# A change to a kernel

A Trainium2 kernel in Tile. Each change is traced through the code before it is run; then its result is given, and at the end why.

## The inputs

From the reference program:

~~~python
D_MODEL = 1024
BATCH = 1
SEQ = 256
DEPTH = 1
CHUNK = 64
N_META = 16
BLOCK = math.gcd(N_META, CHUNK)
N_MIXERS = 2
N_LAYERS_A = (DEPTH + N_MIXERS - 1) // N_MIXERS
N_LAYERS_B = DEPTH // N_MIXERS
EPS = 1e-6
D_FF = 2816
A_HEADS = 8
A_DK = D_MODEL // 2 // A_HEADS
A_DV = D_MODEL // A_HEADS
A_CONV = 4
A_QK = A_HEADS * A_DK
A_V = A_HEADS * A_DV
A_COLS = 2 * A_QK + 2 * A_V + 2 * A_HEADS
B_HEADS = 8
B_DK = 128
B_DV = D_MODEL // B_HEADS
B_F = B_HEADS * B_DK
B_I = B_HEADS * B_DV
B_COLS = 2 * B_F + 2 * B_I
DEPTH_2 = 2
N_A_LAYERS = DEPTH_2 // 2
N_B_LAYERS = DEPTH_2 - N_A_LAYERS
NEG_INF = -1e30
GDN_QK_HEADS = 8
GDN_V_HEADS = 16
GDN_HEAD_DIM = 128
GDN_QK_DIM = GDN_QK_HEADS * GDN_HEAD_DIM
GDN_V_DIM = GDN_V_HEADS * GDN_HEAD_DIM
GDN_CONV_DIM = 2 * GDN_QK_DIM + GDN_V_DIM
GDN_IN_DIM = GDN_CONV_DIM + GDN_V_DIM + 2 * GDN_V_HEADS
GDN_CONV_WIDTH = 4
GDN_CHUNK = 64
SWA_Q_HEADS = 16
SWA_KV_HEADS = 4
SWA_GROUP = SWA_Q_HEADS // SWA_KV_HEADS
SWA_WINDOW = 128
def setup_inputs(seed=0):
    out = dict(first_inputs(seed))
    for name, value in second_inputs(seed + 1).items():
        if name != "x":
            out[name + "_2"] = value
    return out
def setup_inputs(seed=0):
    import zlib
    import numpy as np
    out = dict(_drawn_inputs(seed))
    spreads = {}
    factors = {'a_conv_b': 3.451,
     'a_norm_w_2': 4.205,
     'a_out_norm_w_2': 6.774,
     'kv_norm_w_2': 8.0,
     'b_norm_w_2': 8.0,
     'b_sinks_2': 197.091,
     'ffn_norm_w_2': 4.184,
     'ffn_conv_b_2': 4.063,
     'final_norm_w_2': 22.533,
     'rel_bias_table_2': 3.201}
    for name, (base, spread) in spreads.items():
        noise = np.random.default_rng([zlib.crc32(name.encode()), seed]).standard_normal(out[name].shape)
        drawn = base * np.exp(spread * noise) if base else spread * noise
        out[name] = jnp.asarray(drawn.astype(out[name].dtype))
    for name, factor in factors.items():
        out[name] = (out[name] * factor).astype(out[name].dtype)
    return out
~~~

## The kernel

This version passes the check below. Parts that the changes do not touch are left out, as marked.

~~~python
import math
from contextlib import ExitStack, contextmanager
import numpy as np
import concourse.bass as bass
import concourse.tile as tile
from concourse import mybir
from concourse._compat import with_exitstack
F32 = mybir.dt.float32
F32R = mybir.dt.float32r
I32 = mybir.dt.int32
AF = mybir.ActivationFunctionType
ALU = mybir.AluOpType
AX = mybir.AxisListType
PSUM = bass.MemoryType.PSUM
DRAM = bass.MemoryType.DRAM
D = 1024
KD = 8
NM = 16
SEQ = 256
TT = NM + SEQ
KF = 22
EPS = 1e-6
NEG = -1e30
G_COL = 0
AC_W = 96
AC_B = AC_W + 32
GC_W = AC_B + 8
FC_W = GC_W + 128
FC_B = FC_W + 2 * 132
WO_C = FC_B + 88
NCOL = WO_C + 1
LOOK = 3
K_ID = 0
K_TRI = 128
K_ML = 256
K_GD = 512
K_LV = 640
NKC = K_LV + 64
class Weave:
    def __init__(self, pe):
        self.pe, self.now = pe, 0.0
        self.done, self.fillers, self.chains, self.active, self.delayed = set(), [], [], [], []
    def mark(self, *name):
        self.done.add(name)
    def later(self, gen, lat):
        self.delayed.append([self.now + lat, gen])
    def step(self):
        while self.fillers:
            try:
                r = next(self.fillers[0])
            except StopIteration:
                self.fillers.pop(0)
                return True
            if r is None:
                self.now += self.pe
                return True
            return False
        return False
    def advance(self, c, pool):
        try:
            cost, lat = next(c[1])
            self.now += cost
            c[0] = self.now + lat
        except StopIteration:
            pool.remove(c)
    def need(self, name):
        while name not in self.done:
            ready = [c for c in self.delayed if c[0] <= self.now]
            if ready:
                self.advance(ready[0], self.delayed)
            elif not self.step():
                self.now = min(c[0] for c in self.delayed)
    def run(self, conc):
        while self.chains or self.active or self.delayed or self.fillers:
            for c in list(self.chains):
                if len(self.active) < conc and all(d in self.done for d in c[0]):
                    self.active.append([self.now, c[1]])
                    self.chains.remove(c)
            pick = None
            for pool in (self.delayed, self.active):
                for c in pool:
                    if pick is None and c[0] <= self.now:
                        pick = (c, pool)
            if pick is not None:
                self.advance(*pick)
            elif not self.step():
                wait = [c[0] for c in self.delayed + self.active]
                self.now = min(wait) if wait else self.now
@with_exitstack
def stack_kernel(ctx, tc, w, xt, cols, rows, gw, baw, rel, kc, kb, out, dbg=None, stop=None):
    nc = tc.nc
    V, S, P_, T_ = nc.vector, nc.scalar, nc.gpsimd, nc.tensor
    const = ctx.enter_context(tc.tile_pool(name="const", bufs=1))
    wraw = ctx.enter_context(tc.tile_pool(name="wraw", bufs=4))
    wspl = ctx.enter_context(tc.tile_pool(name="wspl", bufs=5))
    act_p = ctx.enter_context(tc.tile_pool(name="act", bufs=1))
    wk = ctx.enter_context(tc.tile_pool(name="wk", bufs=2))
    sm = ctx.enter_context(tc.tile_pool(name="sm", bufs=2))
    pp = ctx.enter_context(tc.tile_pool(name="pp", bufs=1, space=PSUM))
    rot = [0]
    def ps_mm(tag=None):
        if tag is None:
            rot[0] += 1
            tag = "st" if rot[0] % 3 == 0 else "mm"
        return pp.tile([128, 512], F32, name=tag, tag=tag, bufs=2 if tag == "st" else 4)
    def ps_ax():
        return pp.tile([128, 512], F32, name="ax", tag="ax", bufs=2)
    state = {"next": 0, "half": {}, "extra": None, "end": 0}
    NH = 2 * w.shape[0]
    def in_extra(u):
        return state["extra"] is not None and u < state["end"] and u % 8 in (1, 4, 7)
    def load_half(u, raw=None):
        if raw is None:
            raw = wraw.tile([128, 1024], F32, name="raw", tag="raw")
            nc.sync.dma_start(out=raw, in_=w[u // 2, :, (u % 2) * 1024:(u % 2) * 1024 + 1024])
        pool = state["extra"] if in_extra(u) else wspl
        hi = pool.tile([128, 1024], F32R, name="whi", tag="whi")
        lo = pool.tile([128, 1024], F32R, name="wlo", tag="wlo")
# ... lines 119 to 125 left out
    def more_weights(first, tiles):
        with tc.tile_pool(name="wx", bufs=3) as pool:
            state["extra"], state["end"] = pool, (first + tiles) // 8
            yield
            state["extra"] = None
    def ahead(cur, want):
        while state["next"] < NH and state["next"] <= want:
            u = state["next"]
            extra = in_extra(u)
            live = [v for v in range(cur, u) if state["half"][v][2] is (state["extra"] if extra else wspl)]
            if u > cur and len(live) >= (3 if extra else 5):
                break
            load_half(u)
            state["next"] += 1
    def wtile(base, i):
        t = base + i
        hf = t // 8
        ahead(hf, hf + LOOK)
        hi, lo, _ = state["half"][hf]
        c = (t % 8) * 128
        return hi[:, c:c + 128], lo[:, c:c + 128]
    h = act_p.tile([128, KD, TT], F32, name="h")
    xh = act_p.tile([128, KD, TT], F32R, name="xh")
    xl = act_p.tile([128, KD, TT], F32R, name="xl")
    colt = const.tile([128, NCOL], F32, name="colt")
    kct = const.tile([128, NKC], F32, name="kct")
    rowt = const.tile([128, 64], F32, name="rowt")
    nc.sync.dma_start(out=h[:, 0:2, :], in_=xt[:, 0:2, :])
    nc.scalar.dma_start(out=colt[:, 0:96], in_=cols[:, 0:96])
    raw0 = wraw.tile([128, 1024], F32, name="raw", tag="raw")
# ... lines 156 to 164 left out
    ones = const.tile([128, 128], F32, name="ones")
    V.memset(ones, 1.0)
    epsc = const.tile([128, 2], F32, name="epsc")
    V.memset(epsc[:, 0:1], EPS)
    V.memset(epsc[:, 1:2], 4.0 * EPS)
    dm0 = const.tile([128, 1], F32, name="dm0")
    S.activation(out=dm0, in_=epsc[:, 0:1], func=AF.Silu)
    def after(first, then):
        tc.add_manual_dep(then.ins, first.ins.name,
                          mybir.DependencyInfo(mybir.DependencyClass.NoSync, mybir.DependencyReason.DATA),
                          reason="order")
    lastsilu = [None]
    background = []
    def gcol(i, k):
        return colt[:, G_COL + i * 8 + k:G_COL + i * 8 + k + 1]
    def mm3(ps, wt, x, first, last):
        hi, lo = wt
        xhh, xll = x
        T_.matmul(ps, hi, xhh, start=first, stop=False)
        T_.matmul(ps, hi, xll, start=False, stop=False)
        T_.matmul(ps, lo, xhh, start=False, stop=last)
    def proj_m(base, m, kt, rhs, T, tag=None):
        ps = ps_mm(tag)[:, :T]
        for k in range(kt):
            mm3(ps, wtile(base, m * kt + k), rhs(k), k == 0, k == kt - 1)
        return ps
    def proj(base, nm, kt, rhs, T, evac, group=0, mid=None):
        m = 0
        if group:
            pss = [ps_mm()[:, :T] for _ in range(group)]
            for k in range(kt):
                xhh, xll = rhs(k)
                wts = [wtile(base, k * group + j) for j in range(group)]
                for j in range(group):
                    T_.matmul(pss[j], wts[j][0], xhh, start=(k == 0), stop=False)
                for j in range(group):
                    T_.matmul(pss[j], wts[j][1], xhh, start=False, stop=False)
                for j in range(group):
                    T_.matmul(pss[j], wts[j][0], xll, start=False, stop=(k == kt - 1))
            if mid is not None:
                mid()
            for j in range(group):
                evac(j, pss[j])
            m = group
        for m in range(m, nm):
            evac(m, proj_m(base, m, kt, rhs, T))
    def rsqrt_dve(v, n, pool):
        y = pool.tile([128, n], F32, name="rq_y")
        t = pool.tile([128, n], F32, name="rq_t")
# ... lines 214 to 223 left out
    class Norm:
        def __init__(self, T, pe=False):
            self.T = T
            self.pe = [ps_ax(), ps_ax()] if pe else None
            self.acc = wk.tile([128, TT], F32, name="acc", tag="acc", bufs=2)
            self.n = 0
        def add(self, src, warm=True):
            a = self.acc[:, :self.T]
            if self.pe is not None:
                sq = wk.tile([128, TT], F32, name="sq", tag="sq", bufs=3)
                S.activation(out=sq[:, :self.T], in_=src, func=AF.Square)
                for i in range(2):
                    T_.matmul(self.pe[i][:, 0:1], sq[:, i * 128:i * 128 + 128], ones[:, 0:1],
                              start=self.n == 0, stop=self.n == KD - 1)
                a = sq
            elif self.n == 0:
                S.activation(out=a, in_=src, func=AF.Square)
            else:
                sq = wk.tile([128, TT], F32, name="sq", tag="sq", bufs=3)
                S.activation(out=sq[:, :self.T], in_=src, func=AF.Square)
                if self.n < KD - 1:
                    V.tensor_tensor(out=a, in0=a, in1=sq[:, :self.T], op=ALU.add)
                else:
                    self.last = sq
            self.n += 1
            if self.n == 4 and warm:
                d = sm.tile([128, 1], F32, name="dmy", tag="dmy")
                S.activation(out=d, in_=a[:, 0:1], func=AF.Sqrt)
        def finish(self, half=False, act=True):
            T = self.T
# ... lines 254 to 256 left out
            sd = sm.tile([128, 3], F32, name="sd", tag="sd")
            if self.pe is not None:
                for i in range(n):
                    V.tensor_scalar(out=sd[:, i:i + 1], in0=self.pe[i][:, 0:1], scalar1=c / D, scalar2=c * EPS,
# ... lines 261 to 272 left out
            if act:
                S.activation(out=sd[:, :n], in_=sd[:, :n], func=AF.Sqrt)
                rt = sm.tile([128, 3], F32, name="rt", tag="rt", bufs=3)
# ... lines 276 to 283 left out
            rb = wk.tile([128, TT], F32, name="rb", tag="rb", bufs=2)
            S.copy(rb[:, :T], pb[:, :T])
            self.pb = pb
            return rt, rb
    def prep(k, gi, t0):
        hk = h[:, k, t0:]
        S.activation(out=xh[:, k, t0:], in_=hk, func=AF.Identity, scale=gcol(gi, k))
        V.scalar_tensor_tensor(out=xl[:, k, t0:], in0=hk, scalar=gcol(gi, k),
                               in1=xh[:, k, t0:].bitcast(F32), op0=ALU.mult, op1=ALU.subtract)
    def prep_full(k, gi, t0, rb):
        hk = h[:, k, t0:]
        T = TT - t0
        xn = wk.tile([128, TT], F32, name="xn", tag="sq", bufs=3)
        V.scalar_tensor_tensor(out=xn[:, :T], in0=hk, scalar=gcol(gi, k), in1=rb[:, :T],
                               op0=ALU.mult, op1=ALU.mult)
        S.copy(xh[:, k, t0:], xn[:, :T])
        V.tensor_tensor(out=xl[:, k, t0:], in0=xn[:, :T], in1=xh[:, k, t0:].bitcast(F32), op=ALU.subtract)
    def rescale(gi, t0, rb):
        for k in range(KD):
            prep_full(k, gi, t0, rb)
    def xrhs(t0):
        return lambda k: (xh[:, k, t0:], xl[:, k, t0:])
    def split(dh, dl, src):
        S.copy(dh, src)
        V.tensor_tensor(out=dl, in0=src, in1=dh.bitcast(F32), op=ALU.subtract)
    def done(name):
        if dbg is not None and name in dbg:
            nc.sync.dma_start(out=dbg[name], in_=h)
        return stop == name
    def down(base, kt, rhs, T, t0, post, fin, group=0):
        if post is None:
            def evac(m, ps):
                V.tensor_tensor(out=h[:, m, t0:], in0=ps, in1=h[:, m, t0:], op=ALU.add)
                fin(m)
            proj(base, KD, kt, rhs, T, evac, group)
            return
        gi, half = post
        nrm = Norm(T)
        with tc.tile_pool(name="yg", bufs=1) as yp:
            yg = yp.tile([128, KD, TT], F32, name="yg")
            def evac(m, ps):
                nrm.add(ps)
                S.activation(out=yg[:, m, :T], in_=ps, func=AF.Identity, scale=gcol(gi, m))
            proj(base, KD, kt, rhs, T, evac, group)
            _, rb = nrm.finish(half)
            for m in range(KD):
                t = wk.tile([128, TT], F32, name="t1", tag="t1", bufs=2)
# ... lines 331 to 333 left out
    def ffn(base, T, t0, rb, conv, post, fin, group=4, gi=None):
        with tc.tile_pool(name="hid", bufs=1) as hp, more_weights(base, 66 * KD):
            hh = hp.tile([128, KF, T], F32R, name="hh")
            hl = hp.tile([128, KF, T], F32R, name="hl")
            pend = {}
            def evac(m, ps):
# ... lines 340 to 342 left out
                t = wk.tile([128, TT], F32, name="fu", tag=f"fu{m % 2}", bufs=3 - m % 2)[:, :T]
                if conv is None:
                    V.tensor_tensor(out=t, in0=ps, in1=rb[:, :T], op=ALU.mult)
                else:
                    c = j + KF * (m % 2)
                    wc = lambda tap: colt[:, FC_W + conv * 132 + tap * 44 + c:FC_W + conv * 132 + tap * 44 + c + 1]
                    if m < group:
                        zr = wk.tile([128, TT], F32, name="zr", tag="sq", bufs=3)[:, :T]
# ... lines 351 to 360 left out
                else:
                    s = pend.pop(j)
                    V.tensor_tensor(out=t, in0=s, in1=t, op=ALU.mult)
                    split(hh[:, j, :], hl[:, j, :], t)
            proj(base, 2 * KF, KD, xrhs(t0), T, evac, group=group, mid=None if gi is None else lambda: rescale(gi, t0, rb))
            down(base + 2 * KF * KD, KF, lambda k: (hh[:, k, :], hl[:, k, :]), T, t0, post, fin, 2)
    base = 0
# ... lines 368 to 382 left out
    def fin(m):
        prep(m, 2, 0)
        if m == KD - 1:
            for k in range(KD):
                n1.add(h[:, k, :])
    ffn(base, TT, 0, rb, None, (1, True), fin, group=0)
    base += 66 * KD
    _, rb = n1.finish()
    if done("ffn1"):
        return
    def lnsig(x, n, pool, dep=None):
        a = pool.tile([128, n], F32, name="lg_a")
        V.scalar_tensor_tensor(out=a, in0=x, scalar=-1.0, in1=x, op0=ALU.mult, op1=ALU.max)
        e = pool.tile([128, n], F32, name="lg_e")
        ins = S.activation(out=e, in_=a, func=AF.Exp, scale=-1.0)
        if dep is not None:
            after(dep, ins)
        V.tensor_scalar(out=a, in0=e, scalar1=2.0, scalar2=None, op0=ALU.add)
        V.reciprocal(a, a)
        y = pool.tile([128, n], F32, name="lg_y")
# ... lines 403 to 410 left out
    def fin(m):
        prep(m, 4, NM)
        if m == KD - 1:
            for k in range(KD):
                n2.add(h[:, k, NM:])
    with tc.tile_pool(name="ml", bufs=1) as mp, tc.tile_pool(name="mw", bufs=2) as mq, more_weights(base, 32 * KD):
        qk = mp.tile([128, 8, TT], F32, name="qk")
        va = mp.tile([128, 3, 8, 130], F32, name="va")
        hh = mp.tile([128, 8, SEQ], F32R, name="mhh")
        hl = mp.tile([128, 8, SEQ], F32R, name="mhl")
        P_.memset(va[:, :, :, 128:130], 1.0)
        gwt = mp.tile([128, KD, 16], F32, name="gwt")
        nc.gpsimd.dma_start(out=gwt, in_=gw)
        gwh = mp.tile([128, KD, 16], F32R, name="gwh")
        gwl = mp.tile([128, KD, 16], F32R, name="gwl")
        split(gwh, gwl, gwt)
        def ev_qk(m, ps):
            c = (4, 5, 6, 7, 0, 1, 2, 3)[m]
            zr = wk.tile([128, TT], F32, name="zr", tag="fu0", bufs=3)
            V.tensor_tensor(out=zr, in0=ps, in1=rb, op=ALU.mult)
            wc = lambda tap: colt[:, AC_W + tap * 8 + c:AC_W + tap * 8 + c + 1]
            y = wk.tile([128, TT], F32, name="cy", tag="fu1", bufs=2)
            S.activation(out=y, in_=zr, func=AF.Identity, scale=wc(3), bias=colt[:, AC_B + c:AC_B + c + 1])
            for d in (1, 2, 3):
                V.scalar_tensor_tensor(out=y[:, d:], in0=zr[:, :TT - d], scalar=wc(3 - d), in1=y[:, d:],
                                       op0=ALU.mult, op1=ALU.add)
            lastsilu[0] = S.activation(out=qk[:, c, :], in_=y, func=AF.Silu)
        def ev_v(m, ps):
            vr = wk.tile([128, TT], F32, name="vr", tag="fu0", bufs=3)
            V.tensor_tensor(out=vr, in0=ps, in1=rb, op=ALU.mult)
            pt = ps_ax()
            T_.transpose(pt[:, 0:128], vr[:, NM:NM + 128], ident)
            T_.transpose(pt[:, 128:256], vr[:, NM + 128:], ident)
            T_.transpose(pt[:16, 256:384], vr[:, 0:NM], ident)
            S.copy(va[:, 1:3, m, 0:128], pt[:, 0:256].rearrange("p (a b) -> p a b", a=2))
            S.copy(va[:16, 0, m, 0:128], pt[:16, 256:384])
        proj(base, 4, KD, xrhs(0), TT, ev_v, group=4)
        def vp(m):
            ev_v(m, proj_m(base, vpos[m], KD, xrhs(0), TT))
        def kqp(m):
            ev_qk(m, proj_m(base, kqpos[m], KD, xrhs(0), TT))
# ... lines 452 to 454 left out
        g_sb = mp.tile([128, 3, 16], F32, name="g_sb")
# ... lines 456 to 458 left out
        gr = mp.tile([16, TT], F32, name="gr")
        V.tensor_tensor(out=gr, in0=psg[:16, :TT], in1=rb[:16, :], op=ALU.mult)
        kqp(0)
        vp(4)
        pgt = ps_ax()
        for i, (o, n) in enumerate(((0, 128), (NM, 128), (NM + 128, 128))):
# ... lines 465 to 467 left out
        fx = mp.tile([128, 24], F32, name="fx")
        V.tensor_copy(fx.rearrange("p (a b) -> p a b", a=3), g_sb[:, :, 8:16])
        lg = lnsig(fx, 24, mp)
        lf = mp.tile([128, 3, 8], F32, name="lf")
# ... lines 472 to 474 left out
        kqp(1)
        vp(5)
        psf = ps_ax()
        T_.matmul(psf[:16, 0:8], tri[:16, :16], lf[:16, 0, :], start=True, stop=True)
# ... lines 479 to 483 left out
        F_ = mp.tile([128, 2, 8], F32, name="F_")
        V.tensor_copy(F_, psf[:, 8:24].rearrange("p (a b) -> p a b", a=2))
        G_ = mp.tile([128, 3, 8], F32, name="G_")
# ... lines 487 to 490 left out
        kqp(2)
        vp(6)
        pst = ps_ax()
        T_.transpose(pst[:8, 0:16], G_[:16, 0, :], ident[:16, :16])
        T_.transpose(pst[:8, 16:144], G_[:, 1, :], ident)
        T_.transpose(pst[:8, 144:272], G_[:, 2, :], ident)
        gt = mp.tile([8, TT], F32, name="gt")
        V.tensor_copy(gt, pst[:8, :TT])
        mt = mp.tile([8, TT], F32, name="mt")
        V.tensor_tensor_scan(out=mt, data0=gt, data1=gt, initial=0.0, op0=ALU.max, op1=ALU.max)
        kqp(3)
        vp(7)
        psm = ps_ax()
        for i in range(2):
            T_.transpose(psm[:, i * 8:i * 8 + 8], mt[:, NM + i * 128:NM + i * 128 + 128], ident[:8, :8])
        M_ = mp.tile([128, 2, 8], F32, name="M_")
        V.tensor_copy(M_, psm[:, 0:16].rearrange("p (a b) -> p a b", a=2))
        wms, wxs, pns, ogs = {}, {}, {}, {}
        def exp_after(ins):
            after(lastsilu[0], ins)
        def sc(hd):
# ... lines 512 to 519 left out
            wx = mq.tile([128, 384], F32, name="wx", tag="wx", bufs=3)
# ... lines 521 to 525 left out
            wm = mq.tile([16, 256], F32, name="wm", tag="wm", bufs=3)
# ... lines 527 to 533 left out
        def num(hd):
# ... lines 535 to 542 left out
            dn = sm.tile([128, 2], F32, name="dn", tag="dn")
# ... lines 544 to 547 left out
            hb = mq.tile([128, 2, 128], F32, name="hb", tag="hb")
# ... lines 549 to 551 left out
        def fin_head(hd):
            hb = pns.pop(hd)
            pt = ps_ax()
            for i in range(2):
                T_.transpose(pt[:, i * 128:i * 128 + 128], hb[:, i, :], ident)
            y = mq.tile([128, 256], F32, name="my", tag="my")
            V.scalar_tensor_tensor(out=y, in0=ogs.pop(hd), scalar=1.0, in1=pt[:, 0:256], op0=ALU.add, op1=ALU.mult)
            split(hh[:, hd, :], hl[:, hd, :], y)
        def ogp(m):
            ps = proj_m(base, ogpos[m], KD, xrhs(NM), SEQ)
            t = wk.tile([128, TT], F32, name="ot", tag="fu0", bufs=3)
            V.tensor_tensor(out=t[:, :SEQ], in0=ps, in1=rb[:, NM:], op=ALU.mult)
            og = mq.tile([128, SEQ], F32, name="og", tag="og", bufs=6)
            S.activation(out=og, in_=t[:, :SEQ], func=AF.Tanh, scale=0.5)
            ogs[m] = og
# ... lines 567 to 569 left out
        em = mp.tile([128, 2, 8], F32, name="em")
# ... lines 571 to 586 left out
        base += 8 * KD
    if done("ml"):
        return
    _, rb = n2.finish()
    gdr = ctx.enter_context(tc.tile_pool(name="gdr", bufs=1, space=DRAM))
    ud = [gdr.tile([128, 16, 128], F32, name=f"ud{i}") for i in range(2)]
    xyd = [gdr.tile([128, 16, 256], F32, name=f"xyd{i}") for i in range(2)]
    def zero(i, j):
        nc.gpsimd.dma_start(out=xyd[i][:, 2 * j:2 * j + 2, :].rearrange("p a (b c) -> p (a b) c", c=128),
                            in_=ml_mask[:, 128:256].unsqueeze(1).to_broadcast([128, 4, 128]))
    background[:] = [lambda i=i, j=j: zero(i, j) for i in range(2) for j in range(8)]
    n3 = []
    def fin(m):
        prep(m, 6, NM)
        if m == 0:
            n3.append(Norm(SEQ, True))
        n3[0].add(h[:, m, NM:])
    ffn(base, SEQ, NM, rb, None, (5, True), fin)
    base += 66 * KD
    if done("ffn2"):
        return
    _, rb = n3[0].finish()
    n4 = Norm(SEQ)
    with tc.tile_pool(name="gd", bufs=1) as gp, tc.tile_pool(name="gw", bufs=2) as gq:
        def unit():
            return gp.tile([128, SEQ], F32, name="u1k", tag="u1k", bufs=54)
        def unit_r():
            return gp.tile([128, SEQ], F32R, name="u1k", tag="u1k", bufs=54)
        Vn = gp.tile([128, 2, 16, 128], F32, name="Vn")
        bat = unit()
        nc.gpsimd.dma_start(out=bat, in_=baw.rearrange("p a b -> p (a b)"))
        bah, bal = unit_r(), unit_r()
        split(bah, bal, bat)
        bah = bah.rearrange("p (a b) -> p a b", a=KD)
        bal = bal.rearrange("p (a b) -> p a b", a=KD)
        r16 = [gp.tile([128, 4, 128], F32, name=f"R16_{i}") for i in range(3)]
        for r in r16:
            P_.memset(r, 0.0)
        pss = ps_mm("mm")
        qT, kT = {}, {}
        def conv4(c, ps, scaled=True):
            if not scaled:
                zr = wk.tile([128, TT], F32, name="zr", tag="sq", bufs=3)[:, :SEQ]
                V.tensor_tensor(out=zr, in0=ps, in1=rb[:, :SEQ], op=ALU.mult)
                ps = zr
            wc = lambda tap: colt[:, GC_W + tap * 32 + c:GC_W + tap * 32 + c + 1]
            y = wk.tile([128, TT], F32, name="gy", tag="fu0", bufs=3)[:, :SEQ]
            S.activation(out=y, in_=ps, func=AF.Copy, scale=wc(3))
            for d in (1, 2, 3):
                V.scalar_tensor_tensor(out=y[:, d:], in0=ps[:, :SEQ - d], scalar=wc(3 - d), in1=y[:, d:],
                                       op0=ALU.mult, op1=ALU.add)
            return y
        fill = Weave(pe=0.32)
        def ev_qk(m, ps):
            y = conv4((m + 8) % 16, ps, m >= 4)
            dst = unit()
            (kT if m < 8 else qT)[m % 8] = dst
            lastsilu[0] = S.activation(out=dst, in_=y, func=AF.Silu)
            fill.later(sumsq(m, dst), 4.0 + (6.0 + 2.0 * m if m < 4 else 2.0))
        def sumsq(m, src):
            sq = wk.tile([128, TT], F32, name="sq", tag="sq", bufs=3)
            S.activation(out=sq[:, :SEQ], in_=src, func=AF.Square)
            yield 0.0, 2.0
            for i in range(2):
                T_.matmul(pss[:, i * 16 + m:i * 16 + m + 1], sq[:, i * 128:i * 128 + 128], ones[:, 0:1],
                          start=True, stop=True)
            fill.mark("q", m)
            yield 0.43, 0.0
        def qkp(m):
            ps = ps_mm()[:, :SEQ]
            for k in range(KD):
                mm3(ps, wtile(base, m * KD + k), xrhs(NM)(k), k == 0, k == KD - 1)
                yield
            ev_qk(m, ps)
        def vp(m):
            ps = ps_mm(None if m < 8 else "st")[:, :SEQ]
            b0 = base + (128 + m * KD if m < 8 else 192 + (2 + m) * KD)
            for k in range(KD):
                mm3(ps, wtile(b0, k), xrhs(NM)(k), k == 0, k == KD - 1)
                yield
            y = conv4(16 + m, ps)
            if m < 8:
                lastsilu[0] = S.activation(out=y, in_=y, func=AF.Silu)
            else:
                t = wk.tile([128, TT], F32, name="vs", tag="fu1", bufs=2)[:, :SEQ]
                S.activation(out=t, in_=y, func=AF.Tanh, scale=0.5)
                V.scalar_tensor_tensor(out=y, in0=t, scalar=1.0, in1=y, op0=ALU.add, op1=ALU.mult)
            if m == 7:
                fill.mark("v7")
            fill.later(vt(m, y), 4.5)
        def vt(m, y):
            while ("n",) not in fill.done:
                yield 0.0, 0.5
            pt = ps_ax()
            for i in range(2):
                T_.transpose(pt[:, i * 128:i * 128 + 128], y[:, i * 128:i * 128 + 128], ident)
            for i in range(2):
                S.activation(out=Vn[:, i, m, :], in_=pt[:, i * 128:i * 128 + 128], func=AF.Copy,
                             scale=(nk if m < 8 else nkh)[:, i, m // 2:m // 2 + 1])
            fill.mark("v", m)
            yield 0.43, 0.0
        bar = gp.tile([32, SEQ], F32, name="bar")
        bab = gp.tile([128, 2, 32], F32, name="bab")
        def gates():
            psb = ps_ax()
            for k in range(KD):
                mm3(psb[:32, :SEQ], (bah[:, k, :], bal[:, k, :]), xrhs(NM)(k), k == 0, k == KD - 1)
            S.copy(bar, psb[:32, :SEQ])
            yield 2.6, 2.0
            pbt = ps_ax()
            for i in range(2):
                T_.transpose(pbt[:, i * 32:i * 32 + 32], bar[:, i * 128:i * 128 + 128], ident[:32, :32])
            V.tensor_copy(bab, pbt[:, 0:64].rearrange("p (a b) -> p a b", a=2))
            yield 0.2, 0.0
            fill.mark("b")
        ssk = gp.tile([128, 2, 8], F32, name="ssk")
        nq2 = gp.tile([128, 2, 8], F32, name="nq2")
        nk = gp.tile([128, 2, 8], F32, name="nk")
        nkh = gp.tile([128, 2, 8], F32, name="nkh")
        rk2 = gp.tile([128, 2, 8], F32, name="rk2")
        ax_ = gp.tile([128, 2, 16], F32, name="ax_")
        ea = gp.tile([128, 16], F32, name="ea")
        gg = gp.tile([128, 2, 16], F32, name="gg")
        bt = gp.tile([128, 2, 16], F32, name="bt")
        cc = gp.tile([128, 2, 16], F32, name="cc")
        cn = gp.tile([128, 2, 16], F32, name="cn")
        gc = gp.tile([128, 2, 16], F32, name="gc")
        gx = gp.tile([128, 16], F32, name="gx")
        def ex(*args, **kw):
            after(lastsilu[0], S.activation(*args, **kw))
        def norms():
            psv = pss[:, 0:32].rearrange("p (a b) -> p a b", a=2)
            V.tensor_scalar(out=ssk, in0=psv[:, :, 0:8], scalar1=EPS, scalar2=None, op0=ALU.add)
            V.tensor_scalar(out=nq2, in0=psv[:, :, 8:16], scalar1=EPS, scalar2=4.0 * 128.0 * EPS,
                            op0=ALU.add, op1=ALU.mult)
            sskf = ssk.rearrange("p a b -> p (a b)")
            rk = rsqrt_dve(sskf, 16, gp)
            V.tensor_tensor(out=nk.rearrange("p a b -> p (a b)"), in0=sskf, in1=rk, op=ALU.mult)
            V.tensor_scalar(out=nkh, in0=nk, scalar1=0.5, scalar2=None, op0=ALU.mult)
            V.reciprocal(rk2.rearrange("p a b -> p (a b)"), sskf)
            fill.mark("n")
            yield 0.0, 0.0
        def gates2():
            V.tensor_tensor(out=ax_, in0=bab[:, :, 16:32],
                            in1=rowt[:, 16:32].unsqueeze(1).to_broadcast([128, 2, 16]), op=ALU.add)
            axf = ax_.rearrange("p a b -> p (a b)")
            lg = lnsig(axf, 32, gp, lastsilu[0])
            V.tensor_scalar(out=axf, in0=axf, scalar1=0.0, scalar2=None, op0=ALU.max)
            V.scalar_tensor_tensor(out=axf, in0=lg, scalar=2.0, in1=axf, op0=ALU.mult, op1=ALU.add)
            ex(out=ea, in_=rowt[:, 32:48], func=AF.Exp)
            V.scalar_tensor_tensor(out=gg, in0=ax_, scalar=-1.0, in1=ea.unsqueeze(1).to_broadcast([128, 2, 16]),
                                   op0=ALU.mult, op1=ALU.mult)
            ex(out=bt, in_=bab[:, :, 0:16], func=AF.Exp, scale=-1.0)
            btf = bt.rearrange("p a b -> p (a b)")
            V.tensor_scalar(out=btf, in0=btf, scalar1=1.0, scalar2=None, op0=ALU.add)
            V.reciprocal(btf, btf)
            for i in range(2):
                V.tensor_tensor(out=cc[:, i, :].rearrange("p (a b) -> p a b", b=2),
                                in0=bt[:, i, :].rearrange("p (a b) -> p a b", b=2),
                                in1=rk2[:, i, :].unsqueeze(2).to_broadcast([128, 8, 2]), op=ALU.mult)
            V.tensor_scalar(out=cn, in0=cc, scalar1=-1.0, scalar2=None, op0=ALU.mult)
            yield 0.0, 7.0
            pgc = ps_ax()
            for i in range(2):
                T_.matmul(pgc[:, i * 16:i * 16 + 16], tri, gg[:, i, :], start=True, stop=True)
            T_.matmul(pgc[:, 32:48], ones, gg[:, 0, :], start=True, stop=True)
            V.tensor_copy(gc, pgc[:, 0:32].rearrange("p (a b) -> p a b", a=2))
            V.tensor_tensor(out=gx, in0=pgc[:, 32:48], in1=gc[:, 0, :], op=ALU.subtract)
            yield 0.3, 2.5
            fill.mark("g")
        N21, A, zs, hhs, hls = {}, {}, {}, {}, {}
        def diag(t, n):
            return [bass.AP(tensor=t.tensor, offset=t.offset + (256 * 8 * n + n) * a,
                            ap=[[8 * n, 16], [128 * n, 16], [1, n]]) for a in range(8)]
        def zp(m):
            ps = ps_mm("st")[:, :SEQ]
            b0 = base + 192 + (m if m < 10 else m + 8) * KD
            for k in range(KD):
                mm3(ps, wtile(b0, k), xrhs(NM)(k), k == 0, k == KD - 1)
                yield
            t = wk.tile([128, TT], F32, name="zt", tag="fu1", bufs=2)[:, :SEQ]
            S.activation(out=t, in_=ps, func=AF.Tanh, scale=0.5)
            z = unit()
            V.scalar_tensor_tensor(out=z, in0=t, scalar=1.0, in1=ps, op0=ALU.add, op1=ALU.mult)
            zs[m] = z
            fill.mark("z", m)
        def stage1(q8):
            kt, qt = kT.pop(q8), qT.pop(q8)
# ... lines 775 to 781 left out
            for j in range(2):
# ... lines 783 to 787 left out
                dc = gq.tile([128, 384], F32, name="dc", tag="dc", bufs=2)
# ... lines 789 to 806 left out
        def front(hf):
            for q8 in range(4 * hf, 4 * hf + 4):
                yield from stage1(q8)
            fill.mark("s", hf)
        def invert(hf):
            B = gp.tile([128, 16, 16], F32, name="B", tag="B", bufs=1)
            for a, src in enumerate(diag(ud[hf], 16)):
                (nc.gpsimd if a % 2 else nc.sync).dma_start(out=B[16 * a:16 * a + 16], in_=src)
            Z = gp.tile([128, 16, 16, 2], F32, name="Zs", tag="Zs", bufs=1)
            X, Y = Z[:, :, :, 0], Z[:, :, :, 1]
            P_.memset(Z, 0.0)
            P_.memset(Z.rearrange("p a b t -> p (a b t)")[:, 0:512:34], 1.0)
            yield 0.0, 9.0
            for i in range(1, 16):
                t = gp.tile([128, 15, 15], F32, name="tmp", tag="tmp", bufs=1)
                V.tensor_tensor(out=t[:, 0:i, 0:i], in0=X[:, 0:i, 0:i].rearrange("p k j -> p j k"),
                                in1=B[:, 0:i, i].unsqueeze(1).to_broadcast([128, i, i]), op=ALU.mult)
                V.reduce_sum(out=X[:, i, 0:i], in_=t[:, 0:i, 0:i], axis=AX.X)
                yield 0.0, 0.6
            S.copy(Y, X.rearrange("p i j -> p j i"))
            for a, dst in enumerate(diag(xyd[hf], 32)):
                (nc.gpsimd if a % 2 else nc.sync).dma_start(out=dst, in_=Z[16 * a:16 * a + 16].rearrange("p a b t -> p a (b t)"))
            yield 0.0, 6.0
            fill.mark("i", hf)
        def levels(q8):
            u = [unit(), unit()]
            for j in range(2):
                c0 = 4 * (q8 % 4) + 2 * j
                nc.sync.dma_start(out=u[j], in_=ud[q8 // 4][:, c0:c0 + 2, :])
            XY = gq.tile([128, 4, 256], F32, name="XY", tag="XY", bufs=3)
            g0 = 4 * (q8 % 4)
            nc.sync.dma_start(out=XY, in_=xyd[q8 // 4][:, g0:g0 + 4, :])
            xyv = XY.rearrange("p g (c t) -> p g c t", t=2)
            xyh = XY.rearrange("p g (b h n t) -> p g b h n t", h=2, n=16, t=2)
            X, Y = xyv[:, :, :, 0], xyv[:, :, :, 1]
            yield 0.0, 3.0
            R = r16[q8 % 3]
            def us(g, r0, nr, c0, ncl):
                return u[g // 2][r0:r0 + nr, (g % 2) * 128 + c0:(g % 2) * 128 + c0 + ncl]
            Rh = R.rearrange("p g (b h n) -> p g b h n", h=2, n=16)
            def pv(t):
                return t.rearrange("p (g b n) -> p g b n", g=4, n=16)
            pr = ps_mm("mm")
            for g in range(4):
                T_.matmul(pr[:, g * 64:g * 64 + 64], us(g, 0, 128, 0, 128), xyh[:, g, :, 0, :, 0], start=True, stop=True)
# ... lines 852 to 855 left out
            px = ps_mm("mm")
            for g in range(4):
                T_.matmul(px[:, g * 64:g * 64 + 64], R[:, g, :], xyh[:, g, :, 1, :, 1], start=True, stop=True)
            for g in range(4):
                T_.matmul(px[:, 256 + g * 64:256 + g * 64 + 64], Y[:, g], Rh[:, g, :, 0, :], start=True, stop=True)
            for h_, t_, c in ((0, 0, 256), (1, 1, 0)):
                V.tensor_tensor(out=xyh[:, :, :, h_, :, t_], in0=xyh[:, :, :, h_, :, t_], in1=pv(px[:, c:c + 256]),
                                op=ALU.add)
            yield 1.7, 1.3
            r32 = gq.tile([128, 4, 32], F32, name="r32", tag="r32", bufs=3)
            pr = ps_mm("mm")
            for b in (0, 64):
                for g in range(4):
                    T_.matmul(pr[b + 32:b + 64, g * 32:g * 32 + 32], us(g, b, 32, b + 32, 32), X[b:b + 32, g, b:b + 32],
                              start=True, stop=True)
            for b in (32, 96):
                S.copy(r32[b:b + 32], pr[b:b + 32, 0:128].rearrange("p (g n) -> p g n", g=4))
# ... lines 873 to 886 left out
            r64 = gq.tile([128, 4, 64], F32, name="r64", tag="r64", bufs=3)
# ... lines 888 to 898 left out
        def solve(q8, Y):
            n21 = N21.pop(q8)
            pcs = [unit(), unit()]
            pc = [pcs[g // 2][:, (g % 2) * 128:(g % 2) * 128 + 128] for g in range(4)]
            fill.need(("v", 2 * q8))
            fill.need(("v", 2 * q8 + 1))
            pw = ps_mm("mm")
            for j in range(2):
# ... lines 907 to 926 left out
        def outp(q8, pc):
            aa = A.pop(q8)
            po = ps_mm("mm")
            ss = sm.tile([128, 4], F32, name="ss", tag="ss")
# ... lines 931 to 941 left out
            rv = sm.tile([128, 4], F32, name="rv", tag="rv")
# ... lines 943 to 953 left out
            for j in range(2):
                vh = 2 * q8 + j
                fill.need(("z", vh))
                y = gq.tile([128, 256], F32, name="gyo", tag="gyo", bufs=1)
                V.scalar_tensor_tensor(out=y, in0=pt[:, j * 256:j * 256 + 256], scalar=colt[:, WO_C:WO_C + 1],
                                       in1=zs.pop(vh), op0=ALU.mult, op1=ALU.mult)
                hhs[vh], hls[vh] = unit_r(), unit_r()
                split(hhs[vh], hls[vh], y)
            yield 0.85, 1.5
            fill.mark("h", q8)
        base_o = base + 48 * KD
        def op_first():
            pss = [ps_mm("st")[:, :SEQ], ps_mm("st")[:, :SEQ], ps_ax()[:, :SEQ], ps_ax()[:, :SEQ]]
            for k in range(16):
                while ("h", k // 2) not in fill.done:
                    yield ("h", k // 2)
                for j in range(4):
                    mm3(pss[j], wtile(base_o, 4 * k + j), (hhs[k], hls[k]), k == 0, k == 15)
                    yield
            for j in range(4):
                ev_o(j, pss[j])
        def ev_o(m, ps):
            V.tensor_tensor(out=h[:, m, NM:], in0=ps, in1=h[:, m, NM:], op=ALU.add)
            prep(m, 9, NM)
            n4.add(h[:, m, NM:])
        proj(base, 4, KD, xrhs(NM), SEQ, ev_qk, group=4, mid=lambda: rescale(6, NM, rb))
        fill.fillers = [qkp(m) for m in range(4, 16)] + [vp(m) for m in range(8)] + [zp(m) for m in range(10)]
        fill.fillers += [vp(m) for m in range(8, 16)] + [zp(m) for m in range(10, 16)] + [op_first()]
        fill.chains = [([("q", 4)], gates()), ([("q", m) for m in range(16)], norms()), ([("v7",), ("b",)], gates2()),
                       ([("g",)], front(0)), ([("s", 0)], invert(0)), ([("s", 0)], front(1)),
                       ([("s", 1), ("i", 0)], invert(1))]
        fill.chains += [([("i", q8 // 4)] + ([("h", q8 - 3)] if q8 > 2 else []), levels(q8)) for q8 in range(8)]
        fill.run(5)
        for m in range(4, KD):
            ev_o(m, proj_m(base_o, m, 16, lambda k: (hhs[k], hls[k]), SEQ))
        base += 64 * KD
    if done("gdn"):
        return
    _, rb = n4.finish()
    n5 = Norm(SEQ)
    def fin(m):
        prep(m, 7, NM)
        n5.add(h[:, m, NM:])
    bctx = ctx.enter_context(ExitStack())
    bp = bctx.enter_context(tc.tile_pool(name="bias", bufs=1))
    relt = bp.tile([32, 16], F32, name="relt")
    kbt = bp.tile([33, 384], F32, name="kbt")
    msk = bp.tile([16, 384], F32, name="msk")
    bv = bp.tile([16, 384], F32, name="bv")
    Tb = bp.tile([128, 16, 256], F32, name="Tb")
    bvd = gdr.tile([16, 16, 384], F32, name="bvd")
    def bias_in():
        nc.gpsimd.dma_start(out=relt, in_=rel)
        nc.gpsimd.dma_start(out=kbt, in_=kb)
        nc.gpsimd.dma_start(out=msk, in_=bass.AP(tensor=kb.tensor, offset=kb.offset + 32 * 384, ap=[[0, 16], [1, 384]]))
    def bias_rows():
        pb = ps_ax()
        T_.matmul(pb[:16, 0:384], relt, kbt[:32, :], start=True, stop=True)
        V.tensor_tensor(out=bv, in0=pb[:16, 0:384], in1=msk, op=ALU.add)
        nc.gpsimd.dma_start(out=bvd.rearrange("q h x -> h q x"), in_=bv.unsqueeze(1).to_broadcast([16, 16, 384]))
    def bias_tile(a):
        nc.gpsimd.dma_start(out=Tb[16 * a:16 * a + 16], in_=bass.AP(
            tensor=bvd.tensor, offset=bvd.offset + 127 - 16 * a, ap=[[16 * 384 - 1, 16], [384, 16], [1, 256]]))
    background[:] = [bias_in, lambda: None, bias_rows, lambda: None] + [lambda a=a: bias_tile(a) for a in range(8)]
    ffn(base, SEQ, NM, rb, 0, None, fin, gi=9)
    base += 66 * KD
    if done("ffn3"):
        return
    rt, rb = n5.finish()
    n6 = Norm(SEQ)
    def fin(m):
        prep(m, 10, NM)
        n6.add(h[:, m, NM:])
    with more_weights(base, 20 * KD), tc.tile_pool(name="at", bufs=1) as ap_, tc.tile_pool(name="aw", bufs=2) as aq:
        kk = ap_.tile([128, 2, SEQ], F32, name="kk")
        vt = ap_.tile([128, 2, 256], F32, name="vt")
        hh = ap_.tile([128, 8, SEQ], F32R, name="ahh")
        hl = ap_.tile([128, 8, SEQ], F32R, name="ahl")
        def ev_kv(m, ps):
            if m < 2:
                V.tensor_tensor(out=kk[:, m, :], in0=ps, in1=rb[:, :SEQ], op=ALU.mult)
            else:
                t = wk.tile([128, TT], F32, name="vtt", tag="fu0", bufs=3)[:, :SEQ]
                S.copy(t, ps)
                pt = ps_ax()
                for i in range(2):
                    T_.transpose(pt[:, i * 128:i * 128 + 128], t[:, i * 128:i * 128 + 128], ident)
                for i in range(2):
                    S.activation(out=vt[:, i, (m - 2) * 128:(m - 2) * 128 + 128], in_=pt[:, i * 128:i * 128 + 128],
                                 func=AF.Copy, scale=rt[:, i:i + 1])
        proj(base, 4, KD, xrhs(NM), SEQ, ev_kv, group=4)
# ... lines 1045 to 1048 left out
        def qp(m):
            ps = proj_m(base, m, KD, xrhs(NM), SEQ)
            qt = aq.tile([128, SEQ], F32, name="qt", tag="qt", bufs=2)
            V.tensor_tensor(out=qt, in0=ps, in1=rb[:, :SEQ], op=ALU.mult)
            qts[m] = qt
        def hq_of(m, hf):
            return (m if m < 4 else m + 4) + 4 * hf
        def sco(m):
            qt = qts.pop(m)
            h0 = hq_of(m, 0)
            mx = sm.tile([128, 2, 2], F32, name="mx", tag="mx")
            ss = []
            for hf in range(2):
# ... lines 1062 to 1068 left out
                s = aq.tile([128, 384], F32, name="s", tag="s", bufs=4)
# ... lines 1070 to 1076 left out
            nm = sm.tile([128, 2, 2], F32, name="nm", tag="nm")
            dn = sm.tile([128, 2, 2], F32, name="adn", tag="adn", bufs=3)
            es = sm.tile([128, 2, 2], F32, name="es", tag="es")
# ... lines 1080 to 1093 left out
        def pv(m):
            ss, dn = pts.pop(m)
            pTs = []
            for hf in range(2):
                pt = ps_ax()
                for i in range(3):
                    T_.transpose(pt[:, i * 128:i * 128 + 128], ss[hf][:, i * 128:i * 128 + 128], ident)
                pT = aq.tile([128, 384], F32, name="pT", tag="pT", bufs=3)
                S.copy(pT, pt[:, 0:384])
                pTs.append(pT)
            po = ps_mm()
            for hf in range(2):
                kv = hq_of(m, hf) // 4
                v0 = vt[:, 0, kv * 64:kv * 64 + 64]
                v1 = vt[:, 1, kv * 64:kv * 64 + 64]
                pT = pTs[hf]
                o0 = hf * 64
                T_.matmul(po[:, o0:o0 + 64], pT[:, 0:128], v0, start=True, stop=True)
                T_.matmul(po[:, 128 + o0:128 + o0 + 64], pT[:, 128:256], v0, start=True, stop=False)
                T_.matmul(po[:, 128 + o0:128 + o0 + 64], pT[:, 256:384], v1, start=False, stop=True)
            on = aq.tile([128, 256], F32, name="on", tag="on", bufs=2)
            V.tensor_tensor(out=on.rearrange("p (n f d) -> p n f d", n=2, f=2),
                            in0=po[:, 0:256].rearrange("p (n f d) -> p n f d", n=2, f=2),
                            in1=dn.rearrange("p f n -> p n f").unsqueeze(3).to_broadcast([128, 2, 2, 64]),
                            op=ALU.mult)
            px = ps_ax()
            for i in range(2):
                T_.transpose(px[:, i * 128:i * 128 + 128], on[:, i * 128:i * 128 + 128], ident)
            S.copy(hh[:, m, :], px[:, 0:256])
            V.tensor_tensor(out=hl[:, m, :], in0=px[:, 0:256], in1=hh[:, m, :].bitcast(F32), op=ALU.subtract)
# ... lines 1124 to 1135 left out
    bctx.close()
    if done("attn"):
        return
    _, rb = n6.finish()
    n7 = Norm(SEQ)
    ffn(base, SEQ, NM, rb, 1, None, lambda m: n7.add(h[:, m, NM:]), gi=10)
    base += 66 * KD
    if done("ffn4"):
        return
    _, rb = n7.finish()
    for k in range(KD):
        o = wk.tile([128, TT], F32, name="o", tag="sq", bufs=3)[:, :SEQ]
        V.scalar_tensor_tensor(out=o, in0=h[:, k, NM:], scalar=gcol(11, k), in1=rb[:, :SEQ],
                               op0=ALU.mult, op1=ALU.mult)
        nc.sync.dma_start(out=out[:, k, :], in_=o)
def _tiles(wm, order, group=0):
    k, m = wm.shape
    t = wm.reshape(k // 128, 128, m // 128, 128).transpose(2, 0, 1, 3)[order]
    return np.concatenate([t[:group].transpose(1, 0, 2, 3).reshape(-1, 128, 128), t[group:].reshape(-1, 128, 128)])
def _buckets():
    n = np.arange(128)
    nf = np.maximum(n, 1).astype(np.float32)
    large = 16 + (np.log(nf / np.float32(16)) / np.float32(math.log(8.0)) * np.float32(16)).astype(np.int32)
    return np.where(n < 16, n, np.minimum(large, 31))
def layout(inputs):
# ... lines 1161 to 1164 left out
    d8 = list(range(8))
    parts = []
    wi, wo_, ai = f("ffn_w_in")[0], f("ffn_w_out")[0], f("a_w_in")[0]
    up, dn = f("ffn_w_up_2"), f("ffn_w_down_2")
    gi = f("a_w_in_2")[0]
    parts += [_tiles(wi[0], ff), _tiles(wo_[0], d8, 2)]
    parts += [_tiles(ai[:, :3072], [8, 9, 10, 11, 4, 12, 5, 13, 6, 14, 7, 15, 0, 16, 1, 17, 2, 18, 3, 19, 20, 21, 22, 23], 4),
              _tiles(f("a_w_out")[0], d8, 4)]
    parts += [_tiles(wi[1], ff, 4), _tiles(wo_[1], d8, 2)]
    parts += [_tiles(gi[:, :6144], [*range(8, 16), *range(8), *range(16, 24), *range(32, 42), *range(24, 32), *range(42, 48)], 4),
              _tiles(f("a_w_out_2")[0], d8, 4)]
    parts += [_tiles(up[0], ff, 4), _tiles(dn[0], d8, 2)]
    hp = [hh for j in range(4) for hh in (j, 4 + j)] + [hh for j in range(4) for hh in (8 + j, 12 + j)]
    wq = f("b_w_q_2")[0].reshape(D, 16, 64)[:, hp].reshape(D, D)
    wo2 = f("b_w_o_2")[0].reshape(16, 64, D)[hp].reshape(D, D)
    parts += [_tiles(f("w_kv_2"), [0, 1, 2, 3], 4), _tiles(wq, d8), _tiles(wo2, d8, 4)]
    parts += [_tiles(up[1], ff, 4), _tiles(dn[1], d8, 2)]
    total = sum(p.shape[0] for p in parts)
    w = np.empty((total // 16, 128, 16, 128), np.float32)
    i = 0
    for p in parts:
        n = p.shape[0] // 16
        w[i:i + n] = p.reshape(n, 16, 128, 128).transpose(0, 2, 1, 3)
# ... lines 1188 to 1198 left out
    gw = ai[:, 3072:].reshape(8, 128, 16).transpose(1, 0, 2)
    baw = gi[:, 6144:].reshape(8, 128, 32).transpose(1, 0, 2)
    s = np.arange(128)[:, None]
    t = np.arange(128)[None]
# ... lines 1203 to 1217 left out
def kernel(**inputs):
# ... lines 1219 to 1223 left out
    for n, a in arrs.items():
        arrays[f"in_{n}"] = a
        args[n] = nc.dram_tensor(f"in_{n}", a.shape, mybir.dt.from_np(a.dtype), kind="ExternalInput").ap()
    out = nc.dram_tensor("out_t", (128, 8, SEQ), F32, kind="ExternalOutput").ap()
# ... lines 1228 to 1234 left out
~~~

## The check

Each version is built for the chip and then run in the instruction-level simulator with its race detector on. The run must end, and the outputs must be finite and agree with the reference within bounds. A version can fail by a data race, a semaphore race, a deadlock, NaN or inf, wrong values, a read of memory that it has not written, or a refusal by the build. The simulator fills memory that was never written with NaN and refuses most reads of bytes that still belong to an earlier tile. Tile gives a tile its slot at its first write; tiles of one tag take their slots in the order in which the code first writes them, while other ready work may be reordered; a deadlock over slots is found when the kernel is built.

## Change 1, to the kernel above

~~~diff
--- before.py
+++ after.py
@@ -609,9 +609,9 @@
     n4 = Norm(SEQ)
     with tc.tile_pool(name="gd", bufs=1) as gp, tc.tile_pool(name="gw", bufs=2) as gq:
         def unit():
-            return gp.tile([128, SEQ], F32, name="u1k", tag="u1k", bufs=54)
+            return gp.tile([128, SEQ], F32, name="u1k", tag="u1k", bufs=56)
         def unit_r():
-            return gp.tile([128, SEQ], F32R, name="u1k", tag="u1k", bufs=54)
+            return gp.tile([128, SEQ], F32R, name="u1k", tag="u1k", bufs=56)
         Vn = gp.tile([128, 2, 16, 128], F32, name="Vn")
         bat = unit()
         nc.gpsimd.dma_start(out=bat, in_=baw.rearrange("p a b -> p (a b)"))
@@ -619,7 +619,7 @@
         split(bah, bal, bat)
         bah = bah.rearrange("p (a b) -> p a b", a=KD)
         bal = bal.rearrange("p (a b) -> p a b", a=KD)
-        r16 = [gp.tile([128, 4, 128], F32, name=f"R16_{i}") for i in range(3)]
+        r16 = [gp.tile([128, 4, 128], F32, name=f"R16_{i}") for i in range(2)]
         for r in r16:
             P_.memset(r, 0.0)
         pss = ps_mm("mm")
@@ -660,7 +660,7 @@
             ev_qk(m, ps)
         def vp(m):
             ps = ps_mm(None if m < 8 else "st")[:, :SEQ]
-            b0 = base + (128 + m * KD if m < 8 else 192 + (2 + m) * KD)
+            b0 = base + (128 + m * KD if m < 8 else 192 + (8 + m) * KD)
             for k in range(KD):
                 mm3(ps, wtile(b0, k), xrhs(NM)(k), k == 0, k == KD - 1)
                 yield
@@ -760,7 +760,7 @@
                             ap=[[8 * n, 16], [128 * n, 16], [1, n]]) for a in range(8)]
         def zp(m):
             ps = ps_mm("st")[:, :SEQ]
-            b0 = base + 192 + (m if m < 10 else m + 8) * KD
+            b0 = base + 192 + m * KD
             for k in range(KD):
                 mm3(ps, wtile(b0, k), xrhs(NM)(k), k == 0, k == KD - 1)
                 yield
@@ -840,7 +840,7 @@
             xyh = XY.rearrange("p g (b h n t) -> p g b h n t", h=2, n=16, t=2)
             X, Y = xyv[:, :, :, 0], xyv[:, :, :, 1]
             yield 0.0, 3.0
-            R = r16[q8 % 3]
+            R = r16[q8 % 2]
             def us(g, r0, nr, c0, ncl):
                 return u[g // 2][r0:r0 + nr, (g % 2) * 128 + c0:(g % 2) * 128 + c0 + ncl]
             Rh = R.rearrange("p g (b h n) -> p g b h n", h=2, n=16)
@@ -861,6 +861,7 @@
             for h_, t_, c in ((0, 0, 256), (1, 1, 0)):
                 V.tensor_tensor(out=xyh[:, :, :, h_, :, t_], in0=xyh[:, :, :, h_, :, t_], in1=pv(px[:, c:c + 256]),
                                 op=ALU.add)
+            fill.mark("r", q8)
             yield 1.7, 1.3
             r32 = gq.tile([128, 4, 32], F32, name="r32", tag="r32", bufs=3)
             pr = ps_mm("mm")
@@ -963,6 +964,8 @@
             fill.mark("h", q8)
         base_o = base + 48 * KD
         def op_first():
+            while ("v", 15) not in fill.done:
+                yield ("v", 15)
             pss = [ps_mm("st")[:, :SEQ], ps_mm("st")[:, :SEQ], ps_ax()[:, :SEQ], ps_ax()[:, :SEQ]]
             for k in range(16):
                 while ("h", k // 2) not in fill.done:
@@ -977,12 +980,12 @@
             prep(m, 9, NM)
             n4.add(h[:, m, NM:])
         proj(base, 4, KD, xrhs(NM), SEQ, ev_qk, group=4, mid=lambda: rescale(6, NM, rb))
-        fill.fillers = [qkp(m) for m in range(4, 16)] + [vp(m) for m in range(8)] + [zp(m) for m in range(10)]
-        fill.fillers += [vp(m) for m in range(8, 16)] + [zp(m) for m in range(10, 16)] + [op_first()]
+        fill.fillers = [qkp(m) for m in range(4, 16)] + [vp(m) for m in range(8)] + [zp(m) for m in range(16)]
+        fill.fillers += [vp(m) for m in range(8, 16)] + [op_first()]
         fill.chains = [([("q", 4)], gates()), ([("q", m) for m in range(16)], norms()), ([("v7",), ("b",)], gates2()),
                        ([("g",)], front(0)), ([("s", 0)], invert(0)), ([("s", 0)], front(1)),
                        ([("s", 1), ("i", 0)], invert(1))]
-        fill.chains += [([("i", q8 // 4)] + ([("h", q8 - 3)] if q8 > 2 else []), levels(q8)) for q8 in range(8)]
+        fill.chains += [([("i", q8 // 4)] + [("h", q8 - 3)] * (q8 > 2) + [("r", q8 - 2)] * (q8 > 1), levels(q8)) for q8 in range(8)]
         fill.run(5)
         for m in range(4, KD):
             ev_o(m, proj_m(base_o, m, 16, lambda k: (hhs[k], hls[k]), SEQ))
@@ -1171,7 +1174,7 @@
     parts += [_tiles(ai[:, :3072], [8, 9, 10, 11, 4, 12, 5, 13, 6, 14, 7, 15, 0, 16, 1, 17, 2, 18, 3, 19, 20, 21, 22, 23], 4),
               _tiles(f("a_w_out")[0], d8, 4)]
     parts += [_tiles(wi[1], ff, 4), _tiles(wo_[1], d8, 2)]
-    parts += [_tiles(gi[:, :6144], [*range(8, 16), *range(8), *range(16, 24), *range(32, 42), *range(24, 32), *range(42, 48)], 4),
+    parts += [_tiles(gi[:, :6144], [*range(8, 16), *range(8), *range(16, 24), *range(32, 48), *range(24, 32)], 4),
               _tiles(f("a_w_out_2")[0], d8, 4)]
     parts += [_tiles(up[0], ff, 4), _tiles(dn[0], d8, 2)]
     hp = [hh for j in range(4) for hh in (j, 4 + j)] + [hh for j in range(4) for hh in (8 + j, 12 + j)]
~~~

### Trace

1. The hunks, in order.
- `unit`, `unit_r`: tag `u1k` goes from 54 to 56 slots of [128, 256] fp32, 1024 bytes per partition each.
- `r16`: three tiles [128, 4, 128] fp32 become two.
- `vp`: for m ≥ 8 the weight base becomes `192 + (8 + m) * KD`.
- `zp`: the weight base becomes `192 + m * KD`.
- `levels`: `R = r16[q8 % 2]`.
- `levels`: new mark `("r", q8)` after the `px` adds.
- `op_first`: holds back its `st` and `ax` PSUM tiles until mark `("v", 15)`.
- Fillers: `zp(0..15)` now all precede `vp(8..15)`. `levels(q8)` also depends on `("r", q8 - 2)`.
- `layout`: column blocks 32..47 precede 24..31.

2. SBUF. Two more `u1k` slots add 2048 bytes per partition. One `R16` tile of 4 × 128 × 4 = 2048 bytes goes away. The net change is zero.

3. Do the weight indices match the layout? Each position in the order list is `KD` = 8 tiles. Positions 0..15 hold k and q, 16..23 hold blocks 16..23, 24..39 hold blocks 32..47, and 40..47 hold blocks 24..31.
- `zp(0)`: tile 192, position 24, block 32. `zp(10)`: tile 272, position 34, block 42. `zp(15)`: tile 312, position 39, block 47.
- `vp(8)`: 192 + 128 = 320, position 40, block 24. `vp(15)`: 192 + 184 = 376, position 47, block 31.
- `conv4(16 + m, ps)` gives channels 24..31 for those blocks, and `base_o = base + 48 * KD` = 384 follows directly.

The fillers consume tiles in rising order, which suits `ahead`. The indices agree.

4. Can two live chains share an `R`? `levels(q8)` and `levels(q8 - 2)` use the same tile. The printed reads of `R` are `R[:, g, :]` and `Rh[:, g, :, 0, :]` in the `px` matmuls, both traced before `fill.mark("r", q8)`. `levels(2)` starts only after `("r", 0)`, `levels(7)` only after `("r", 5)`. The new writer is thus traced after the old readers, and Tile orders accesses to one tile. Lines 852 to 855, which presumably fill `R`, and lines 873 to 898 are left out. On the printed lines this closes. Both tiles are zeroed by `P_.memset(r, 0.0)` first.

5. Can the Python scheduler itself stall? `solve` calls `fill.need(("v", 2 * q8))`, which steps the fillers and the delayed list from inside a chain. `vp` never yields a name, so all of `vp(8..15)` can be stepped, and each `vt` sits in `delayed`. `op_first` yields `("v", 15)`, `step` returns False, and `need` then takes `min` over `delayed`. When `need` lacks `("v", m)` and all `vp` are finished, `vt(m)` is still in `delayed`, so the list is not empty. `vt` marks before its last yield. Tracing terminates.

6. What does the new gate in `op_first` cover? Without it, `op_first` would follow `vp(15)` directly, take both `ax` slots, and `vt(15)` would need `ps_ax()` later. With it, the last `vt` has written its `pt` before `op_first` asks. The printed `solve`, `outp` and `levels` use `ps_mm("mm")`. The `pt` of `outp` is made in left-out lines. The `ax` hazard from the reordering is closed by `while ("v", 15) not in fill.done`.

7. Does `fu0` (3 slots) survive? `y` of `vp(m)` is read by `vt(m)` 4.5 time units later. One filler takes 8 × 0.32 = 2.56 units. At most `y(m)`, `y(m+1)`, `y(m+2)` overlap, since `y(m+3)` comes at least 7.68 later and both `run` and `need` serve ready delayed work first. Eight `vp` in a row already occur in the old order with the same spacing, and the arithmetic gives three live tiles at most.

8. How many `u1k` tiles can be live at once? A slot request that waits on readers traced later on the same engine is a cycle. The printed sources are:
- `bat`, `bah`, `bal`: 3, freed after `gates`.
- `kT`, `qT`: 16, popped two per `stage1`.
- `zs`: up to 16, each freed in `outp`.
- `u`: 2 per `levels` chain. `pcs`: 2 per `solve`. At most three chains are live through `("h", q8 - 3)`, giving up to 12.
- `hhs`, `hls`: 4 per `q8`, 32 in all, live until `ev_o(m, proj_m(base_o, ...))`.
- `N21`, `A`: made in `stage1`, left out, so their tag is not visible.

9. When are the `z` tiles written relative to the chains? `("v7",)` is marked after 20 fillers. `gates2` then has latencies 7.0 and 2.5, about four fillers, before `("g",)`. `front(0)` follows, then `invert(0)` with 9.0 + 15 × 0.6 + 6.0 = 24 units before `("i", 0)`, while `front(1)` runs alongside. Time passes by filler steps or by chain cost. So between four and roughly thirteen `zp` are traced before `levels(0)` starts, plus those in the latencies of `front`. In the old order the count of live `z` stopped at 10 while eight `vp` ran, and `vp` takes no unit. In the new order it climbs on to 16, up to six more, against two more slots.

10. Where is the peak? Take the moment after both fronts. `kT`, `qT` are gone. With k chains finished the printed tiles are `z`: 16 − 2k, `hhs`/`hls`: 4k, chains: up to 12.
- k = 0: 28. k = 3: 34. k = 5: 38. k = 8: 32.

In the old order `zp(10..15)` were the last fillers before `op_first`, so by k of about 3 all `z` were very likely written there too, and the late counts match. The printed peak of 38 is far under 54, which means the passing constant is set either with slack or by tiles of left-out lines. The difference of 16 or more points to `N21` and `A` across eight `q8`. Those shrink as k grows, so such a peak would sit at small k, where the extra `z` tiles land. This cannot be counted from the printed lines.

11. Does the shift in `v` timing ease it? `invert(1)` depends on `("i", 0)` and takes another 24 units, and `levels(0..2)` run meanwhile. `solve(0..3)` need only `v` 0..7. At k = 0 the new order holds at most 16 `z`; the old held 10, or more if the fillers had passed `vp(15)`, 18 fillers after `v7`, about 46 units. `outp(0)` comes after 9.5 + `front(0)` + 24 + the latencies of `levels`, `solve`, `outp`, which is near that figure. The old count at its peak was therefore plausibly above 10, narrowing the gap toward the two added slots.

12. Weighing. Space is neutral, indices agree, `R` reuse is closed by `("r", q8 - 2)`, and no new operand or instruction appears. No fault is certain on the printed lines. The open risk is a slot deadlock on `u1k` from the six earlier `z` tiles, which depends on lines left out. The riskiest new access that can be traced is `op_first` taking both `ax` slots right after `vp(15)`, closed by `while ("v", 15) not in fill.done`. The forecast is a pass, with a deadlock found at build as the runner-up.

Verdict before the run: it passes the check (chance of passing: 60 in 100).

### Result

The version passed the check.

## Why change 1 passed

A near version deadlocked:

~~~text
DeadlockException: Deadlock detected!
Tile ax_10350 (needed by I-10351, InstMatmult from kernel.py::682) is waiting for a slot of tag 'ax' (without tag= or offset=, a tile's tag is its name) of pool 'pp' (bufs=2); all of that tag's slots are held by ax_10276, ax_10277.
Tile st_10739 (needed by I-10747, InstMatmult from kernel.py::183) is waiting for a slot of tag 'st' (without tag= or offset=, a tile's tag is its name) of pool 'pp' (bufs=2); all of that tag's slots are held by st_10274, st_10275.
[cut]
~~~

From that version to this one:

~~~diff
--- before.py
+++ after.py
@@ -965,4 +965,6 @@
         base_o = base + 48 * KD
         def op_first():
+            while ("v", 15) not in fill.done:
+                yield ("v", 15)
             pss = [ps_mm("st")[:, :SEQ], ps_mm("st")[:, :SEQ], ps_ax()[:, :SEQ], ps_ax()[:, :SEQ]]
             for k in range(16):
~~~

The weakest place is the tail of the filler list: the change moves `zp(10..15)` forward, so `op_first` now follows `vp(15)` directly. `vp(15)` only schedules `fill.later(vt(m, y), 4.5)`. The rule, from the code and confirmed by the message: tag `ax` has `bufs=2`, and `op_first` holds both slots until `ev_o`, after every `("h", k // 2)`. `("h", 7)` needs `solve(7)`, which needs `("v", 15)`, which `vt(15)` marks after writing its own `ps_ax()` tile.

The near version lacked the gate. Its message shows `ax_10276, ax_10277` and `st_10274, st_10275` held: four consecutive tiles, matching the `pss` line of `op_first`. The waiter `ax_10350` is needed at line 682. Counted from line 660, where the `vp` hunk starts, that line is the `T_.transpose` into `pt` in `vt`; the message does not give `m`. `st_10739` is needed at line 183, the first matmul of `mm3`; the message does not name the caller. Tile found the cycle while building, so no program resulted.

`while ("v", 15) not in fill.done` makes the last `vt` write its `pt` before `op_first` takes the slots. In the original kernel six `zp` fillers, 6 × 2.56 = 15.36 units, separated `vp(15)` from `op_first`, longer than the 4.5 delay. A chip run was not run.

The trace in hindsight. Step 6 decided it: it named the `ax` cycle and the gate that the near version's deadlock confirms. Step 11's "latencies of `levels`, `solve`, `outp`, which is near that figure" is a guess that neither run tests; its 18 × 2.56 = 46.08 holds. Step 8 is false as a general rule in "A slot request that waits on readers traced later on the same engine is a cycle": Tile may reorder ready work, so a cycle arises only where those readers depend on the waiting write, as they do behind `vt`. No printed number recounts wrong: tiles 192, 272, 312, 320, 376, 384; totals 28, 34, 38, 32; 24 units for `invert`. Steps 4, 6 (the `pt` of `outp`), 8, 10 and 11 rested on left-out lines or guesses. The pass settles the open doubt: 56 `u1k` slots suffice, and `R` reuse over two tiles gives right values in the simulator. The trace never examined the two `st` slots, which the message also lists.

To carry over. When a reorder of fillers puts a step that holds every slot of a PSUM tag directly after work whose delayed tail still needs that tag, check that a gate makes the tail's tile get written first.
